# A change to a kernel

A Trainium2 kernel in raw Bass. Each change is traced through the code before it is run; then its result is given, and at the end why.

## The inputs

From the reference program:

~~~python
D_MODEL = 1024
BATCH = 1
SEQ = 1024
DEPTH = 1
DEC_BATCH = 1
DEC_SEQ = 64
PAST_LEN = 128
CHUNK = 64
SB_HEADS = 8
SB_HEAD_DIM = 128
SB_WIDTH = SB_HEADS * SB_HEAD_DIM
Q_BLOCK = 128
HG_HEADS = 8
HG_KEY_DIM = 128
HG_VAL_DIM = 128
HG_KEY_WIDTH = HG_HEADS * HG_KEY_DIM
HG_VAL_WIDTH = HG_HEADS * HG_VAL_DIM
HG_BLOCK = CHUNK // 4
LB_FLOOR = 1e-30
N_EXPERTS = 64
TOP_K = 8
N_GROUPS = 8
TOPK_GROUPS = 4
D_EXPERT = 256
D_SHARED = 256
ROUTE_SCALE = 2.5
EXPERT_BLOCK = 128
NEG_BIG = -1e9
ALPHA = (2 * DEPTH) ** 0.25
BETA = (8 * DEPTH) ** -0.25
LN_EPS = 1e-5
RMS_EPS = 1e-6
IN_SPLITS = (SB_WIDTH, SB_WIDTH, SB_WIDTH, HG_KEY_WIDTH, HG_KEY_WIDTH, HG_VAL_WIDTH, HG_VAL_WIDTH, D_MODEL, D_MODEL)
IN_WIDTH = sum(IN_SPLITS)
kernel_name = "stickbreak_hgrn2_moe_deepnorm_stream"
F32 = jnp.float32
_drawn_inputs = setup_inputs
def setup_inputs(seed: int = 0) -> dict:
    key = jax.random.key(seed)
    ks = jax.random.split(key, 24)
    def nrm(k, shape, scale):
        return jax.random.normal(k, shape, F32) * scale
    col_scale = jnp.asarray(np.concatenate(
        [np.full((s,), BETA if i in (2, 5) else 1.0, np.float32) for i, s in enumerate(IN_SPLITS)]))
    return {
        "x_prompt": nrm(ks[0], (BATCH, SEQ, D_MODEL), 1.0),
        "x_sample": nrm(ks[1], (DEC_BATCH, DEC_SEQ, D_MODEL), 1.0),
        "cache_sb_k": nrm(ks[2], (DEPTH, DEC_BATCH, PAST_LEN, SB_HEADS, SB_HEAD_DIM), 1.0),
        "cache_sb_v": nrm(ks[3], (DEPTH, DEC_BATCH, PAST_LEN, SB_HEADS, SB_HEAD_DIM), BETA),
        "state_hgrn": nrm(ks[4], (DEPTH, DEC_BATCH, HG_HEADS, HG_KEY_DIM, HG_VAL_DIM), 0.5),
        "ln_in_g": 1.0 + nrm(ks[5], (D_MODEL,), 0.02),
        "ln_in_b": nrm(ks[6], (D_MODEL,), 0.02),
        "w_in": nrm(ks[7], (DEPTH, D_MODEL, IN_WIDTH), D_MODEL ** -0.5) * col_scale,
        "w_out": nrm(ks[8], (DEPTH, SB_WIDTH, D_MODEL), SB_WIDTH ** -0.5 * BETA),
        "hg_norm": 1.0 + nrm(ks[9], (DEPTH, HG_VAL_DIM), 0.02),
        "hg_lb_logits": nrm(ks[10], (DEPTH, HG_KEY_WIDTH), 0.1),
        "ln1_g": 1.0 + nrm(ks[11], (DEPTH, D_MODEL), 0.02),
        "ln1_b": nrm(ks[12], (DEPTH, D_MODEL), 0.02),
        "w_router": nrm(ks[13], (DEPTH, D_MODEL, N_EXPERTS), D_MODEL ** -0.5),
        "router_bias": nrm(ks[14], (DEPTH, N_EXPERTS), 0.01),
        "w_exp_gate": nrm(ks[15], (DEPTH, N_EXPERTS, D_MODEL, D_EXPERT), D_MODEL ** -0.5),
        "w_exp_up": nrm(ks[16], (DEPTH, N_EXPERTS, D_MODEL, D_EXPERT), D_MODEL ** -0.5),
        "w_exp_down": nrm(ks[17], (DEPTH, N_EXPERTS, D_EXPERT, D_MODEL), D_EXPERT ** -0.5 * BETA),
        "w_sh_gate": nrm(ks[18], (DEPTH, D_MODEL, D_SHARED), D_MODEL ** -0.5),
        "w_sh_up": nrm(ks[19], (DEPTH, D_MODEL, D_SHARED), D_MODEL ** -0.5),
        "w_sh_down": nrm(ks[20], (DEPTH, D_SHARED, D_MODEL), D_SHARED ** -0.5 * BETA),
        "ln2_g": 1.0 + nrm(ks[21], (DEPTH, D_MODEL), 0.02),
        "ln2_b": nrm(ks[22], (DEPTH, D_MODEL), 0.02),
    }
def setup_inputs(seed=0):
    import zlib
    import numpy as np
    out = dict(_drawn_inputs(seed))
    spreads = {}
    factors = {'cache_sb_k': 3.578, 'state_hgrn': 8.0, 'hg_norm': 3.02, 'ln2_g': 2.749, 'ln2_b': 2.828}
    for name, (base, spread) in spreads.items():
        noise = np.random.default_rng([zlib.crc32(name.encode()), seed]).standard_normal(out[name].shape)
        drawn = base * np.exp(spread * noise) if base else spread * noise
        out[name] = __import__('jax').numpy.asarray(drawn.astype(out[name].dtype))
    for name, factor in factors.items():
        out[name] = (out[name] * factor).astype(out[name].dtype)
    return out
~~~

## The kernel

This version passes the check below. Parts that the changes do not touch are left out, as marked.

~~~python
from contextlib import ExitStack
import concourse.bass as bass
import numpy as np
from concourse import mybir
F32 = mybir.dt.float32
I32 = mybir.dt.int32
U32 = mybir.dt.uint32
F32R = mybir.dt.float32r
ACT = mybir.ActivationFunctionType
ALU = mybir.AluOpType
AX = mybir.AxisListType
P = 128
D = 1024
KT = D // P
SEQ, DEC, PAST = 1024, 64, 128
T = SEQ + DEC
NT = (T + P - 1) // P
HEADS = 8
NE, NGRP, TOPG, TOPK = 64, 8, 4, 8
EPG = NE // NGRP
FE = 256
ROUTE_SCALE = 2.5
NEG_BIG = -1e9
ALPHA = 2.0 ** 0.25
LN_EPS, RMS_EPS = 1e-5, 1e-6
LB_FLOOR = 1e-30
SCALE = P ** -0.5
# ... lines 28 to 33 stand in the diff
RANK_CAPS = [(4, 192), (10, 176), (28, 160), (40, 152), (50, 144), (NE, 128)]
PLACE_CAP = [next(cap for end, cap in RANK_CAPS if r < end) for r in range(NE)]
LEAST = min(PLACE_CAP)
OVB = max(min(n * -(-(T - LEAST) // P), (T * TOPK - n * (LEAST + 1)) // P + n) for n in range(1, NE + 1)
          if n * (LEAST + 1) <= T * TOPK)
SLOTS = NE * CAP + OVB * P
# ... lines 40 to 42 left out
(C_SQ, C_SK, C_SV, C_HQ, C_HF, C_HI, C_HG, C_GS, C_GH) = range(0, 9 * D, D)
def rows(t):
    return P if t < NT - 1 else T - P * (NT - 1)
def absolute(dve, out, x):
    return dve.scalar_tensor_tensor(out=out, in0=x, scalar=-1.0, in1=x, op0=ALU.mult, op1=ALU.max)
class Chain:
    def __init__(self, eng, sem):
        self.eng, self.sem, self.n = eng, sem, 0
    def __call__(self, ins):
        self.n += 1
        ins.then_inc(self.sem, 1)
        self.eng.wait_ge(self.sem, self.n)
class Phase:
    def __init__(self, nc, names, software_dma=()):
        self.nc, self.stack = nc, ExitStack()
        self.sems = [self.stack.enter_context(nc.semaphore(n)) for n in names.split()]
        self.queued = [self.sems[names.split().index(n)] for n in software_dma]
    def __enter__(self):
        self.block_ctx = self.nc.Block()
        return self.block_ctx.__enter__(), self.sems
    def __exit__(self, *a):
        self.block_ctx.__exit__(*a)
        self.nc.all_engine_barrier()
        for s in self.queued:
            self.nc.gpsimd.dma_reset(range(s.num, s.num + 1))
            self.nc.gpsimd.sem_clear(s)
        numbers = sorted(s.num for s in self.sems)
        starts = [n for n in numbers if n - 1 not in numbers]
        for n in starts:
            self.nc.sync.sem_clear(range(n, min(k for k in range(n, 257) if k not in numbers)))
        self.nc.all_engine_barrier()
        self.stack.close()
# ... lines 75 to 91 left out
def build(nc, a, o):
    ctx = ExitStack()
    with ctx:
        def sb(name, shape, dt=F32):
            return ctx.enter_context(nc.sbuf_tensor(name, shape, dt))
        def dram(name, shape, dt=F32):
            return nc.dram_tensor(name, shape, dt, kind="Internal").ap()
        xn_d = dram("xn_d", [NT * P, D])
        h2_d = dram("h2_d", [T, D])
        mT_d = dram("mT_d", [P, HEADS, T])
        ps = ctx.enter_context(nc.psum_tensor("ps", [P, 8, 512], F32))
        ident = sb("ident", [P, P])
        ones = sb("ones", [P, P])
        st = sb("st", [P, 2, 20])
        before = sb("before", [P, P])
        place, order = sb("place", [P, NE]), sb("order", [P, NE], I32)
        tok_d = dram("tok_d", [SLOTS, 2], U32)
        plan_d = dram("plan_d", [OVB + 1, 1], I32)
        gates_d = dram("gates_d", [T, NE])
        only_d = dram("only_d", [OVB, NE])
        ys_d = dram("ys_d", [T, D])
        dest_d = dram("dest_d", [P, NT, TOPK], U32)
# ... lines 114 to 120 stand in the diff
            xT = [msb(name, [P, KT, T], F32R) for name in ("xTh", "xTl")]
            woh, wol = (x[:, :, 0:D] for x in xT)
            with ExitStack() as c2:
                trir = c2.enter_context(nc.sbuf_tensor("trir", [P, 2, P], F32R))
                cap = c2.enter_context(nc.sbuf_tensor("cap", [P, P], F32))
                masks = c2.enter_context(nc.sbuf_tensor("masks", [P, NL + 1, P], F32))
                lbc = c2.enter_context(nc.sbuf_tensor("lbc", [P, 4, HEADS], F32))
# ... lines 128 to 139 stand in the diff
def constants(nc, ident, ones, before):
    with Phase(nc, "set_up") as (block, (set_up,)):
        @block.gpsimd
        def _(pool):
            pool.memset(ident[:, :], 0.0).then_inc(set_up, 1)
# ... lines 145 to 149 left out
            pool.affine_select(out=ident[:, :], in_=ident[:, :], compare_op=ALU.not_equal, fill=1.0, base=0,
                               pattern=[[-1, P]], channel_multiplier=1).then_inc(set_up, 1)
            pool.wait_ge(set_up, 5)
class Weights:
    def __init__(self, nc, name):
        self.nc, self.name = nc, name
    def __enter__(self):
        self.stack = ExitStack()
        self.raw = self.stack.enter_context(self.nc.sbuf_tensor(self.name + "_raw", [P, 2, KT, P], F32))
# ... lines 159 to 230 left out
def mixer(nc, a, o, xn_d, st, xT, woh, wol, ps, ident, ones, before, trir, cap, masks, lbc, small, mT_d):
# ... lines 232 to 241 left out
    with ExitStack() as c:
        def sb(name, shape, dt=F32):
            return c.enter_context(nc.sbuf_tensor(name, shape, dt))
        w = c.enter_context(Weights(nc, "w_mix"))
        qT, kT, rT, bT, kh, tmp, lsa, hg, gh, gs, oT, osbT = (
# ... lines 247 to 257 left out
        with ExitStack() as entry_only:
            xr = entry_only.enter_context(nc.sbuf_tensor("xr_m", [P, 4, D], F32))
            g_in, b_in = (entry_only.enter_context(nc.sbuf_tensor(n + "_m", [P, D], F32)) for n in ("g_in", "b_in"))
# ... lines 261 to 264 left out
        with Phase(nc, "arrived0 arrived1 rounded split mm_done act_read dve_read hn_in ck_in cv_in s_in v_out k_out s_out m_out "
# ... lines 266 to 276 left out
            arrived = (arrived0, arrived1)
            x_in, x_out = (xr0, xr1, xr2, xr3), (xs0, xs1, xs2, xs3)
# ... lines 279 to 320 left out
            def _(sp):
                def load(g):
                    kind, h = S.groups[g]
                    if g >= 2:
                        sp.wait_ge(split, g - 1)
                    c0 = COLUMNS[kind] + h * P
                    sp.dma_start(w.raw[:, g % 2, :, :], a["w_in"][0].rearrange("(k p) n -> p k n", p=P)[:, :, c0:c0 + P]) \
                        .then_inc(arrived[g % 2], 16)
# ... lines 329 to 412 left out
            def _(pe):
# ... lines 414 to 446 left out
                def attention(h):
# ... lines 448 to 464 left out
                    def shape(n):
# ... lines 466 to 589 left out
            def _(act):
# ... lines 591 to 628 left out
                def attention(h):
                    u0 = NU * h
                    def shape(n):
# ... lines 632 to 776 left out
            def _(dve):
# ... lines 778 to 815 left out
                def attention(h):
                    u0 = NU * h
                    def shape(n):
# ... lines 819 to 1039 left out
            def _(pool):
# ... lines 1041 to 1160 left out
                assert n == CONSTANTS
                for i in range(*S.pre):
                    split_due(i)
                for h in range(HEADS):
# ... lines 1165 to 1171 stand in the diff
            return c.enter_context(nc.sbuf_tensor(name, shape, dt))
        mT = sb("mTo", [P, 2, HEADS, P])
        mh, ml = (sb(n, [P, 2, HEADS, P], F32R) for n in ("mTh", "mTl"))
        gcol, bcol = sb("gcol1", [P, D]), sb("bcol1", [P, D])
        y = sb("y1", [P, 2, D])
        xT = sb("h2T", [P, KT, T])
        wr, rb = sb("wr", [P, KT, NE]), sb("rb", [P, NE])
        wg, wu, wd = sb("swg", [P, KT, FE]), sb("swu", [P, KT, FE]), sb("swd", [P, 2, D])
        hT, sl, ys = sb("shT", [P, 2, T]), sb("ssl", [P, 2, 368]), sb("ys", [P, 2, D])
        gates, chosen = sb("gates", [P, NT, NE]), sb("chosen", [P, NT, NE])
        picks = sb("picks", [P, NT, TOPK], U32)
# ... lines 1183 to 1191 left out
        pairs = sb("pairs", [P, NT, TOPK, 2], U32)
        dest = sb("dest", [P, NT, TOPK], U32)
        num = sb("num", [P, 4, NE])
# ... lines 1195 to 1197 left out
        hot, prod = sb("hot", [P, TOPK, NE]), sb("prod_", [P, TOPK, NE])
        pf, df = sb("pf", [P, TOPK]), sb("df", [P, TOPK])
# ... lines 1200 to 1202 left out
        tie, key, more, fewer, room, limit = (hot[:, k, :] for k in range(6))
        OB, TB, RB, POS, G, U = (0, 1), 2, 4, 5, 6, 7
        NUM, BASE, STEP, _ = (num[:, k, :] for k in range(4))
        gu = [(f, ci) for ci in range(3) for f in range(2)]
# ... lines 1207 to 1218 stand in the diff
            def _(sp):
                def m_load(t):
                    m = rows(t)
                    if t >= 2:
                        sp.wait_ge(m_low, t - 1)
                    sp.dma_start(mT[:, t % 2, :, 0:m], mT_d[:, :, t * P:t * P + m]).then_inc(m_in[t % 2], 16)
                def x_load(t):
                    m = rows(t)
                    if t >= 2:
                        sp.wait_ge(stored[t % 2], 16 * (t // 2))
                        sp.wait_ge(t_done, t - 1)
                    sp.dma_start(y[:m, t % 2, :], xn_d[t * P:t * P + m, :]).then_inc(x_in[t % 2], 16)
# ... lines 1231 to 1238 left out
                sp.wait_ge(pooled, 4)
                sp.dma_start(tok_d.rearrange("(p n) o -> p (n o)", p=P), fill[:, :]).then_inc(filled, 16)
                for dst, n in ((wg, "w_sh_gate"), (wu, "w_sh_up"), (wd, "w_sh_down")):
                    sp.dma_start(dst[:, :, :], a[n][0].rearrange("(k p) n -> p k n", p=P)).then_inc(w_in, 16)
                for t in range(NT):
                    m = rows(t)
                    if t + 2 < NT:
                        m_load(t + 2)
                    sp.wait_ge(y_ready, t + 1)
# ... lines 1248 to 1253 stand in the diff
                sp.dma_start(picks_d[:, :, :], picks[:, :, :]).then_inc(kept, 16)
# ... lines 1255 to 1267 stand in the diff
            def _(pe):
                def project(t, b):
                    m = rows(t)
                    if b == 0:
# ... lines 1272 to 1277 left out
                    mm.then_inc(mm_done, 1)
                def turn(t):
                    m = rows(t)
                    pe.wait_ge(y_ready, t + 1)
# ... lines 1282 to 1285 left out
                    mm.then_inc(t_done, 1)
                def scores(t):
# ... lines 1288 to 1291 left out
                    if t:
                        pe.wait_ge(s_done, t)
# ... lines 1294 to 1375 left out
                counts()
                gate_up(5)
                shared(5)
# ... lines 1379 to 1384 stand in the diff
                def sums(t):
                    m = rows(t)
                    stt = st[:m, t % 2, :]
                    dve.wait_ge(x_in[t % 2], 16 * (t // 2 + 1))
                    for b in range(2):
                        half = y[:m, t % 2, cols(b)]
                        dve.wait_ge(mm_done, 2 * t + b + 1)
# ... lines 1392 to 1485 left out
                def blocks():
                    dve.wait_ge(ordered, 1)
# ... lines 1488 to 1497 left out
                    ch(dve.tensor_tensor(cnt[:, 0, :], ps[:, RB, 0:NE], room[:, :], ALU.subtract))
                    for k in range(-(-(T - LEAST) // P)):
# ... lines 1500 to 1507 left out
                    ch(dve.tensor_scalar(STEP, cnt[:, 1, :], float(P), float(NE * CAP), ALU.mult, ALU.add))
                    ch(dve.tensor_tensor(STEP, STEP, limit[:, :], ALU.subtract))
                    ch(dve.tensor_scalar(cnt[:, 0, :], cnt[:, 3, :], rowf[:, 0:1], None, ALU.is_le))
                    ch(dve.tensor_reduce(planf[:, 0:1], cnt[:, 0, :], AX.X, ALU.add))
                    ch(dve.tensor_scalar(planf[:, 0:1], planf[:, 0:1], float(NE - 1), None, ALU.min))
# ... lines 1513 to 1518 stand in the diff
                ch(dve.tensor_copy(NUM, numi[:, :]))
                ch(dve.tensor_copy(rowf[:, 0:1], rowi[:, :]))
                ch(dve.tensor_scalar(BASE, NUM, float(CAP), None, ALU.mult))
# ... lines 1522 to 1539 left out
                route(NT - 1)
                slots(NT - 2)
                hidden(4)
                slots(NT - 1)
# ... lines 1544 to 1549 stand in the diff
                    m = rows(t)
                    act.wait_ge(t_done, t + 1)
                    for b in range(2):
                        act.activation(xT[:, 4 * b:4 * b + 4, t * P:t * P + m],
# ... lines 1554 to 1558 left out
                def sigmoid(t):
# ... lines 1560 to 1563 left out
                    act.activation(s[:m, t % 2, :], ps[:m, RB, 0:NE], ACT.Sigmoid).then_inc(s_done, 1)
                def silu(n):
                    f, ci = gu[n]
                    c0, cw = CHUNKS[ci]
                    act.wait_ge(g_done, n + 1)
                    if n >= 2:
                        act.wait_ge(h_done, n - 1)
                    act.activation(sl[:, n % 2, 0:cw], ps[:, G, 0:cw], ACT.Silu).then_inc(sl_done, 1)
                def rows_out(t):
                    m = rows(t)
                    act.wait_ge(d_done, 2 * t + 1)
                    if t >= 2:
                        act.wait_ge(y_out[t % 2], 16 * (t // 2))
# ... lines 1577 to 1615 left out
                    rows_out(t)
                    store(t)
                silu(4)
                silu(5)
# ... lines 1620 to 1627 stand in the diff
                    m = rows(t)
                    tile = [x[:, t % 2, :, 0:m] for x in (mT, mh, ml)]
                    pool.wait_ge(m_high, t + 1)
                    split_low(pool, tile[2], tile[0], tile[1]).then_inc(m_low, 1)
                def shift(t):
                    m = rows(t)
                    pool.wait_ge(scaled, t + 1)
                    pool.tensor_tensor(y[:m, t % 2, :], y[:m, t % 2, :], bcol[:m, :], ALU.add).then_inc(y_ready, 1)
                def send(t):
                    m = rows(t)
                    pool.wait_ge(dest_done, t + 1)
                    if t == 0:
                        pool.wait_ge(filled, 16)
                    for k in range(TOPK):
                        pool.indirect_dma_start(out=tok_d[:, :], out_offset=bass.IndirectOffsetOnAxis(ap=dest[:m, t, k:k + 1], axis=0),
                                                in_=pairs[:m, t, k, :], in_offset=None, bounds_check=last_slot,
                                                oob_is_err=False).then_inc(sent, 16)
                last_slot = pool.to_reg(SLOTS - 1)
                pool.memset(fill[:, :], NOBODY).then_inc(pooled, 1)
                pool.iota(tokens[:, :], pattern=[[P, NT]], base=0, channel_multiplier=1).then_inc(pooled, 1)
                pool.iota(numi[:, :], pattern=[[1, NE]], base=0, channel_multiplier=0).then_inc(pooled, 1)
                pool.iota(rowi[:, :], pattern=[[0, 1]], base=0, channel_multiplier=1).then_inc(pooled, 1)
                pool.wait_ge(m_low, 1)
                low(1)
                for x in (picks[:, NT - 1, :], dest[:, NT - 1, :], pairs[:, NT - 1, :, :]):
                    pool.memset(x, 0).then_inc(pooled, 1)
                pool.memset(earlier[:, :, :], 1.0).then_inc(pooled, 1)
                pool.wait_ge(pooled, 8)
                pool.affine_select(out=earlier[:, :, :], in_=earlier[:, :, :], compare_op=ALU.is_ge, fill=0.0, base=-1,
                                   pattern=[[1, NGRP], [-1, NGRP]], channel_multiplier=0).then_inc(pooled, 1)
                pool.wait_ge(par_in, 32)
                for t in range(NT):
                    if t >= 1 and t + 1 < NT:
                        low(t + 1)
                    shift(t)
                    if t >= 4:
# ... lines 1664 to 1671 stand in the diff
    tiles = [1 + (n > 0) for n in second]
# ... lines 1673 to 1687 stand in the diff
        xhl = sb("xghl", [P, KT, 2 * CAP], F32R)
# ... lines 1689 to 1701 stand in the diff
                x = a[n][0, bass.ds(e, 1)]
# ... lines 1703 to 1709 stand in the diff
            def low_part(dve, which, e):
                raw, hi, lo = ((wg, wgh, wgl), (wu, wuh, wul), (wd, wdh, wdl))[which]
                dve.wait_ge(high[which], e + 1)
                split_low(dve, lo[:, :, :], raw[:, e % 2, :, :], hi[:, :, :]).then_inc(low[which], 1)
            def transposed(e):
                cap, c2 = PLACE_CAP[e], second[e]
                out = [(xhl[:, :, 0:P], xhl[:, :, cap:cap + P], ps[:, TB:TB + 2, :].rearrange("p b (k n) -> p (b k) n", n=P))]
                if c2:
                    out.append((xhl[:, :, P:cap], xhl[:, :, cap + P:2 * cap],
                                ps[:, TB + 2, 0:KT * c2].rearrange("p (k n) -> p k n", n=c2)))
                return out
            def hidden_parts(e, first, at):
                b, c2 = e % 2, second[e]
                src = hT[:, 0:2 * PLACE_CAP[e]].rearrange("p (f n) -> p f n", f=2)
                out = [(first[:, b, :, :], src[:, :, 0:P])]
                if c2:
                    out.append((h2[:, b, :, at:at + c2], src[:, :, P:]))
                return out
            def row_tiles(e):
                return ((0, P), (1, second[e]))[:tiles[e]]
# ... lines 1730 to 1736 stand in the diff
                        expert[e] = sp.value_load(order[0:1, e:e + 1], min_val=0, max_val=NE - 1)
                    weights = source(names[which], expert[e])
                    if which == DOWN:
                        sp.dma_start(raw[:, e % 2, :, :], weights).then_inc(arrived[e % 2], 16)
# ... lines 1741 to 1751 stand in the diff
                            sp.wait_ge(low[which], e + 1)
                            load(which, e + 2)
# ... lines 1754 to 1773 stand in the diff
                                                oob_is_err=False).then_inc(x_in[b], 16)
                def add(e):
                    b = e % 2
                    pool.wait_ge(y_ready, 2 * upto[e + 1])
                    if second[e]:
                        pool.wait_ge(y_merged, 2 * doubles[e + 1])
                    if e:
                        pool.wait_ge(stored[1 - b], 16 * of_buffer[1 - b][e])
# ... lines 1782 to 1789 stand in the diff
                    add(e)
                for b in range(2):
                    pool.wait_ge(stored[b], 16 * of_buffer[b][NE])
            @block.tensor
            def _(pe):
                def turn(e):
                    b, c2 = e % 2, second[e]
                    pe.wait_ge(x_in[b], 16 * of_buffer[b][e + 1])
                    if e:
                        pe.wait_ge(x_low, upto[e])
                    for k in range(KT):
                        mm = pe.transpose(ps[:, TB + k // 4, k % 4 * P:(k % 4 + 1) * P], xg[:, b, 0, k * P:(k + 1) * P], ident[:, :])
                    if c2:
                        for k in range(KT):
                            mm = pe.transpose(ps[:, TB + 2, k * c2:(k + 1) * c2], xg[:c2, b, 1, k * P:(k + 1) * P], ident[:c2, :c2])
                    mm.then_inc(t_done, 1)
                def gate_up(e):
                    cap = PLACE_CAP[e]
                    pe.wait_ge(x_low, upto[e + 1])
                    for which, wh, wl, bank, done in ((GATE, wgh, wgl, GB, g_done), (UP, wuh, wul, UB, u_done)):
                        pe.wait_ge(low[which], e + 1)
                        for f in range(2):
                            if bank + f:
                                wait_copied(e - 2, DB.index(bank + f))
                            elif e:
                                pe.wait_ge(gu_sum, 2 * e)
# ... lines 1816 to 1822 left out
                def wait_copied(e, n):
                    if e >= 0:
                        pe.wait_ge(y_ready, 2 * upto[e] + min(n + 1, 2 * tiles[e]))
                        if n >= 2 and second[e]:
                            pe.wait_ge(y_merged, 2 * doubles[e] + n - 1)
                def down(e, following):
                    b, cap = e % 2, PLACE_CAP[e]
                    pe.wait_ge(low[DOWN], e + 1)
                    pe.wait_ge(h_done, upto[e + 1])
                    for n in range(2 * tiles[e]):
                        j, q = divmod(n, 2)
                        m = second[e]
                        if following and n in (1, 2):
                            pe.wait_ge(gu_sum, 2 * e + n + 2)
                        if e and n == 0:
                            wait_copied(e - 1, 0)
                        for f in range(2):
                            high_w, low_w = (x[:, f, q * 512:(q + 1) * 512] for x in (wdh, wdl))
                            if j:
                                both = h2[:, b, f, 0:LOW + m]
                                pe.matmul(ps[:LOW + m, DB[n], :], both, low_w, start=f == 0, stop=False)
                                mm = pe.matmul(ps[:LOW + m, DB[n], :], both, high_w, start=False, stop=f == 1)
# ... lines 1845 to 1856 stand in the diff
                    if e + 1 < NE:
                        turn(e + 1)
                    if e:
                        down(e - 1, True)
                down(NE - 1, False)
            @block.scalar
            def _(act):
                def x_high_part(e):
                    act.wait_ge(t_done, e + 1)
                    for hi, _, src in transposed(e):
                        split_high(act, hi, src).then_inc(x_high, 1)
                def hidden_high(e):
                    act.wait_ge(h_s, e + 1)
                    if e >= 2:
                        act.wait_ge(d_done, 2 * upto[e - 1])
                    for part, src in hidden_parts(e, hh, 0):
                        split_high(act, part, src).then_inc(h_high, 1)
                def copy_rows(e):
                    b = e % 2
                    act.activation(wcol[:, b, :], tabw[:, e:e + 1, :].rearrange("p a j -> p (a j)"), ACT.Copy).then_inc(w_ready, 1)
                    act.wait_ge(w_ready, e + 1)
                    for n in range(2 * tiles[e]):
                        j, q = divmod(n, 2)
                        m = (P, second[e])[j]
                        act.wait_ge(d_done, 2 * upto[e] + n + 1)
                        if n == 0 and e >= 2:
                            act.wait_ge(stored[b], 16 * of_buffer[b][e])
# ... lines 1884 to 1890 stand in the diff
                for e in range(NE):
                    cap = PLACE_CAP[e]
                    if e:
                        high_part(act, DOWN, e - 1)
                    if e + 1 < NE:
                        high_part(act, GATE, e + 1)
                    act.wait_ge(u_done, e + 1)
                    if e:
                        act.wait_ge(h_s, e)
                    act.activation(up[:, 0:2 * cap].rearrange("p (f n) -> p f n", f=2), ps[:, UB:UB + 2, cap:2 * cap],
                                   ACT.Copy).then_inc(u_part, 1)
                    act.wait_ge(gu_sum, 2 * e + 1)
                    act.activation(sl[:, 0:2 * cap], gate[:, 0:2 * cap], ACT.Silu).then_inc(s_done, 1)
# ... lines 1904 to 1910 left out
                high_part(act, DOWN, NE - 1)
                copy_rows(NE - 1)
            @block.vector
            def _(dve):
                def x_low_part(e):
                    for n, (hi, lo, src) in enumerate(transposed(e)):
                        dve.wait_ge(x_high, upto[e] + n + 1)
                        split_low(dve, lo, src, hi).then_inc(x_low, 1)
                def merge(e):
                    b, c2 = e % 2, second[e]
                    if not c2:
                        return
                    for q in range(2):
                        dve.wait_ge(y_ready, 2 * upto[e] + 3 + q)
# ... lines 1925 to 1941 stand in the diff
                for e in range(NE):
                    cap = PLACE_CAP[e]
                    if e >= 2:
                        merge(e - 2)
                    if e:
                        low_part(dve, DOWN, e - 1)
                    dve.wait_ge(g_done, e + 1)
                    if e:
                        dve.wait_ge(s_done, e)
                    gate_of, up_of = (x[:, 0:2 * cap].rearrange("p (f n) -> p f n", f=2) for x in (gate, up))
                    dve.tensor_copy(gate_of, ps[:, GB:GB + 2, cap:2 * cap]).then_inc(gu_part, 1)
                    dve.wait_ge(gu_part, e + 1)
                    dve.tensor_tensor(gate_of, gate_of, ps[:, GB:GB + 2, 0:cap], ALU.add).then_inc(gu_sum, 1)
                    if e + 1 < NE:
                        low_part(dve, GATE, e + 1)
                    dve.wait_ge(u_part, e + 1)
                    dve.tensor_tensor(up_of, up_of, ps[:, UB:UB + 2, 0:cap], ALU.add).then_inc(gu_sum, 1)
                    dve.wait_ge(gu_sum, 2 * e + 2)
                    dve.wait_ge(s_done, e + 1)
                    if e:
                        dve.wait_ge(h_high, upto[e])
                    dve.tensor_tensor(hT[:, 0:2 * cap], sl[:, 0:2 * cap], up[:, 0:2 * cap], ALU.mult).then_inc(h_s, 1)
                    if e + 1 < NE:
                        x_low_part(e + 1)
                    dve.wait_ge(h_high, upto[e + 1])
                    for (lo, src), (hi, _) in zip(hidden_parts(e, hl, LOW), hidden_parts(e, hh, 0)):
                        split_low(dve, lo, src, hi).then_inc(h_done, 1)
# ... lines 1969 to 1973 left out
def late_slots(nc, tok_d, dest_d, picks_d, pairs_d, step_d, limit_d):
    with ExitStack() as c:
        def sb(name, shape, dt=F32):
            return c.enter_context(nc.sbuf_tensor(name, shape, dt))
        dest, picks = sb("ldest", [P, NT, TOPK], U32), sb("lpicks", [P, NT, TOPK], U32)
        pairs, step = sb("lpairs", [P, NT, TOPK, 2], U32), sb("lstep", [P, NE])
        numi, num, limit = sb("lnumi", [P, NE], I32), sb("lnum", [P, NE]), sb("llimit", [P, NE])
        lim = sb("llim", [P, NT * TOPK])
        pf, df, before = (sb(n, [P, NT * TOPK]) for n in ("lpf", "ldf", "lbefore"))
        hot, prod = sb("lhot", [P, TOPK, NE]), sb("lprod", [P, TOPK, NE])
        with Phase(nc, "lin numbered ldve placed lout", ("lout",)) as (block, (lin, numbered, ldve, placed, lout)):
# ... lines 1985 to 2021 left out
            def _(pool):
# ... lines 2023 to 2025 left out
                for t in range(NT):
                    m = rows(t)
                    for k in range(TOPK):
                        pool.indirect_dma_start(out=tok_d[:, :], out_offset=bass.IndirectOffsetOnAxis(ap=dest[:m, t, k:k + 1], axis=0),
                                                in_=pairs[:m, t, k, :], in_offset=None, bounds_check=last_slot,
                                                oob_is_err=False).then_inc(lout, 16)
                pool.wait_ge(lout, 16 * NT * TOPK)
def overflow(nc, a, ps, ident, h2_d, ys_d, tok_d, plan_d, gates_d, only_d, dest_d, picks_d, pairs_d, step_d, limit_d, bufs):
    wg, wu, wd, xg, sl, yo = bufs
    with ExitStack() as c:
# ... lines 2036 to 2043 left out
        with nc.Fori(0, OVB) as i:
            with nc.If(i < total):
                with Phase(nc, "oin ocl ox ot ocp ogu os oh od osc oy oout", ("ox", "oout")) as (block, (
# ... lines 2047 to 2058 left out
                    def _(pool):
# ... lines 2060 to 2064 left out
                        pool.indirect_dma_start(out=gr[:, :], out_offset=None, in_=gates_d[:, :], in_offset=at,
                                                bounds_check=T - 1, oob_is_err=False).then_inc(ox, 16)
                        pool.indirect_dma_start(out=yo[:, 0, 0, :], out_offset=None, in_=ys_d[:, :], in_offset=at,
                                                bounds_check=T - 1, oob_is_err=False).then_inc(ox, 16)
                        pool.indirect_dma_start(out=xg[:, 0, 0, :], out_offset=None, in_=h2_d[:, :],
                                                in_offset=at, bounds_check=T - 1, oob_is_err=False).then_inc(ox, 16)
                        pool.wait_ge(oy, 2)
                        pool.indirect_dma_start(out=ys_d[:, :], out_offset=at, in_=yo[:, 0, 0, :], in_offset=None,
                                                bounds_check=T - 1, oob_is_err=False).then_inc(oout, 16)
# ... lines 2074 to 2114 left out
def combine(nc, a, o, ys_d, h2_d):
    with ExitStack() as c:
# ... lines 2117 to 2122 left out
        with Phase(nc, "par_in x_in0 x_in1 x_in2 x_in3 x_in4 x_in5 x_in6 x_in7 x_in8 eps_set summed centre spread_ready root_ready inverted "
# ... lines 2124 to 2126 left out
            x_in = (x_in0, x_in1, x_in2, x_in3, x_in4, x_in5, x_in6, x_in7, x_in8)
# ... lines 2128 to 2202 left out
~~~

## The check

Each version is built for the chip and then run in the instruction-level simulator with its race detector on. The run must end, and the outputs must be finite and agree with the reference within bounds. A version can fail by a data race, a semaphore race, a deadlock, NaN or inf, wrong values, a read of memory that it has not written, or a refusal by the build. The simulator fills memory that was never written with NaN and refuses most reads of bytes that still belong to an earlier tile. The race detector takes semaphore waits and drains, with what follows from them, as order. Queue order serves between TensorE's matmuls and transposes, except in the row-tile case below; on another engine it does not order a compute instruction's write after an earlier compute instruction's read, whatever the distance. It also counts as data races, when nothing orders them, two engines on one PSUM bank and 32-partition quadrant, reads included; two matmuls from different row tiles of one tiling mode into one bank and quadrant; and two Pool instructions in which different Q7 cores both read or both write the same 16 partitions, the cores being counted from each operand's start partition. A wait on an engine's compute instruction covers its earlier compute instructions. Most reads of SBUF or PSUM bytes last written under another tensor's name are refused, padding included.

## Change 1, to the kernel above

~~~diff
--- before.py
+++ after.py
@@ -28,6 +28,7 @@
 LN_SHIFT = 50
 LN2 = float(np.log(2.0))
 CAP = 192
+LOW = 64
 LATE = 1 << 16
 NOBODY = 4 * T
 STATIC = 2
@@ -114,7 +115,15 @@
         picks_d = dram("picks_d", [P, NT, TOPK], U32)
         pairs_d = dram("pairs_d", [P, NT * TOPK * 2], U32)
         step_d, limit_d = dram("step_d", [P, NE]), dram("limit_d", [P, NE])
+        kept, yo0, yo1, xi0, xi1 = (ctx.enter_context(nc.semaphore(n)) for n in ("kept", "yo0", "yo1", "xi0", "xi1"))
+        def first_experts(stack, suffix):
+            return [stack.enter_context(nc.sbuf_tensor(n + suffix, shape, dt)) for n, shape, dt in (
+                ("wg", [P, 2, KT, FE], F32), ("wu", [P, 2, KT, FE], F32), ("wd", [P, 2, 2, D], F32), ("xg", [P, 2, 2, D], F32),
+                ("tab", [P, NE, 2], U32), ("tabw", [P, NE, 2], F32), ("tb", [NE, CAP, 2], U32), ("tbf", [NE, CAP], F32),
+                ("twice", [NE, 2, LOW], F32))]
         constants(nc, ident, ones, before)
+        with ExitStack() as c2:
+            early = first_experts(c2, "_early")
         with ExitStack() as mix_ctx:
             def msb(name, shape, dt=F32):
                 return mix_ctx.enter_context(nc.sbuf_tensor(name, shape, dt))
@@ -128,12 +137,14 @@
                 small = c2.enter_context(nc.sbuf_tensor("small", [P, 2], F32))
                 mixer(nc, a, o, xn_d, st, xT, woh, wol, ps, ident, ones, before, trir, cap, masks, lbc, small, mT_d)
             bridge(nc, a, ps, ident, ones, before, st, woh, wol, mT_d, xn_d, h2_d, ys_d, tok_d, plan_d, gates_d, only_d, dest_d,
-                   picks_d, pairs_d, step_d, limit_d, place, order)
+                   picks_d, pairs_d, step_d, limit_d, place, order, early, kept, (yo0, yo1), (xi0, xi1))
         with ExitStack() as c2:
-            bufs = [c2.enter_context(nc.sbuf_tensor(n, shape, F32)) for n, shape in (
-                ("wg", [P, 2, KT, FE]), ("wu", [P, 2, KT, FE]), ("wd", [P, 2, 2, D]), ("xg", [P, 2, 2, D]),
+            wg, wu, wd, xg, tab, tabw = first_experts(c2, "")[:6]
+            bufs = [wg, wu, wd, xg] + [c2.enter_context(nc.sbuf_tensor(n, shape, F32)) for n, shape in (
                 ("sl", [P, 2 * CAP]), ("yo", [P, 2, 2, D]))]
-            experts(nc, a, ps, ident, tok_d, h2_d, ys_d, place, order, bufs)
+            experts(nc, a, ps, ident, h2_d, ys_d, order, tab, tabw, bufs, kept, (yo0, yo1), (xi0, xi1))
+            for sem in (kept, yo0, yo1, xi0, xi1):
+                nc.sync.sem_clear(range(sem.num, sem.num + 1))
             overflow(nc, a, ps, ident, h2_d, ys_d, tok_d, plan_d, gates_d, only_d, dest_d, picks_d, pairs_d, step_d, limit_d,
                      bufs)
         combine(nc, a, o, ys_d, h2_d)
@@ -1165,7 +1176,8 @@
                     attention(h)
                     hgrn(h)
 def bridge(nc, a, ps, ident, ones, before, st, woh, wol, mT_d, xn_d, h2_d, ys_d, tok_d, plan_d, gates_d, only_d, dest_d, picks_d,
-           pairs_d, step_d, limit_d, place, order):
+           pairs_d, step_d, limit_d, place, order, early, kept, y_out, x_early):
+    ewg, ewu, ewd, exg, tab, tabw, tb, tbf, twice = early
     FILL = SLOTS // P
     with ExitStack() as c:
         def sb(name, shape, dt=F32):
@@ -1207,12 +1219,13 @@
         down = [(t, b) for t in range(NT) for b in range(2)]
         with Phase(nc, "r_in par_in m_in0 m_in1 x_in0 x_in1 m_high m_low mm_done sum_done dve_s var_ready root_ready scaled y_ready "
                        "stored0 stored1 t_done h_copied r_done s_done chosen_done routed pos_done slot_read dest_done sent filled "
-                       "w_in g_done u_done sl_done h_done d_done y_left y_right yo0 yo1 pooled cnt_done ranked ordered planned kept") as (
+                       "w_in g_done u_done sl_done h_done d_done y_left y_right pooled cnt_done ranked ordered planned "
+                       "early_in tb_in tb_f tbT_done tab_s") as (
                 block, (r_in, par_in, m_in0, m_in1, x_in0, x_in1, m_high, m_low, mm_done, sum_done, dve_s, var_ready, root_ready,
                         scaled, y_ready, stored0, stored1, t_done, h_copied, r_done, s_done, chosen_done, routed, pos_done, slot_read,
-                        dest_done, sent, filled, w_in, g_done, u_done, sl_done, h_done, d_done, y_left, y_right, yo0, yo1, pooled,
-                        cnt_done, ranked, ordered, planned, kept)):
-            x_in, m_in, stored, y_out = (x_in0, x_in1), (m_in0, m_in1), (stored0, stored1), (yo0, yo1)
+                        dest_done, sent, filled, w_in, g_done, u_done, sl_done, h_done, d_done, y_left, y_right, pooled,
+                        cnt_done, ranked, ordered, planned, early_in, tb_in, tb_f, tbT_done, tab_s)):
+            x_in, m_in, stored = (x_in0, x_in1), (m_in0, m_in1), (stored0, stored1)
             def cols(b):
                 return slice(b * 512, (b + 1) * 512)
             @block.sync
@@ -1248,6 +1261,11 @@
                     sp.dma_start(h2_d[t * P:t * P + m, :], y[:m, t % 2, :]).then_inc(stored[t % 2], 16)
                     if t + 2 < NT:
                         x_load(t + 2)
+                sp.wait_ge(mm_done, 2 * NT)
+                for e in range(STATIC):
+                    for raw, n in ((ewg, "w_exp_gate"), (ewu, "w_exp_up")):
+                        sp.dma_start(raw[:, e, :, :], a[n][0, e]).then_inc(early_in, 16)
+                    sp.dma_start(ewd[:, e, :, :], a["w_exp_down"][0, e].rearrange("(k p) n -> p k n", p=P)).then_inc(early_in, 16)
                 sp.wait_ge(routed, NT)
                 sp.dma_start(gates_d[0:SEQ, :].rearrange("(t p) e -> p t e", p=P), gates[:, 0:NT - 1, :]).then_inc(kept, 16)
                 sp.dma_start(gates_d[SEQ:T, :], gates[:DEC, NT - 1, :]).then_inc(kept, 16)
@@ -1255,13 +1273,16 @@
                 sp.wait_ge(dest_done, NT)
                 sp.dma_start(dest_d[:, :, :], dest[:, :, :]).then_inc(kept, 16)
                 sp.dma_start(pairs_d[:, :], pairs[:, :, :, :].rearrange("p t k o -> p (t k o)")).then_inc(kept, 16)
+                sp.wait_ge(sent, 16 * NT * TOPK)
+                sp.dma_start(tb[:, :, :].rearrange("e s o -> e (s o)"), tok_d[0:NE * CAP, :].rearrange("(e s) o -> e (s o)", e=NE)) \
+                    .then_inc(tb_in, 16)
                 sp.wait_ge(planned, 1)
                 sp.dma_start(plan_d[0:OVB, :], plan[0:OVB, 0:1]).then_inc(kept, 16)
                 sp.dma_start(plan_d[OVB:OVB + 1, :], plan[0:1, 1:2]).then_inc(kept, 16)
                 sp.dma_start(only_d[:, :], only[0:OVB, :]).then_inc(kept, 16)
                 sp.dma_start(step_d[:, :], STEP).then_inc(kept, 16)
                 sp.dma_start(limit_d[:, :], limit[:, :]).then_inc(kept, 16)
-                sp.wait_ge(kept, 16 * 10)
+                sp.wait_ge(early_in, 16 * 3 * STATIC)
                 sp.wait_ge(stored[0], 16 * 5)
                 sp.wait_ge(stored[1], 16 * 4)
             @block.tensor
@@ -1379,6 +1400,11 @@
                 order_out()
                 for t in range(6, NT):
                     shared(t)
+                pe.wait_ge(tb_f, 2)
+                pe.wait_ge(planned, 1)
+                for n, lhs in enumerate((tbf[:, 0:P], tb[:, 0:P, 1].bitcast(F32), tbf[:, P:], twice[:, :, :].rearrange("e o s -> e (o s)"))):
+                    mm = pe.matmul(ps[:lhs.shape[-1], RB, n * NE:(n + 1) * NE], lhs, place[:NE, :], start=True, stop=True)
+                mm.then_inc(tbT_done, 1)
             @block.vector
             def _(dve):
                 ch = Chain(dve, dve_s)
@@ -1513,6 +1539,14 @@
                     ch(dve.tensor_copy(planf[:, 1:2], cnt[:, 3, NE - 1:NE]))
                     ch(dve.tensor_copy(plan[:, :], planf[:, :]))
                     dve.tensor_scalar(only[:, :], NUM, planf[:, 0:1], None, ALU.is_equal).then_inc(planned, 1)
+                def tables():
+                    dve.wait_ge(tb_in, 16)
+                    dve.tensor_copy(twice[:, :, :], tb[:, P:P + LOW, 1].bitcast(F32).unsqueeze(1).to_broadcast([NE, 2, LOW])).then_inc(tb_f, 1)
+                    dve.tensor_copy(tbf[:, :], tb[:, :, 0]).then_inc(tb_f, 1)
+                    dve.wait_ge(tbT_done, 1)
+                    for j, m in ((0, P), (1, CAP - P)):
+                        dve.tensor_copy(tab[:m, :, j], ps[:m, RB, 2 * j * NE:(2 * j + 1) * NE]).then_inc(tab_s, 1)
+                        dve.tensor_copy(tabw[:, :, j], ps[:, RB, (2 * j + 1) * NE:(2 * j + 2) * NE]).then_inc(tab_s, 1)
                 dve.wait_ge(m_high, 1)
                 split_low(dve, ml[:, 0, :, :], mT[:, 0, :, :], mh[:, 0, :, :]).then_inc(m_low, 1)
                 dve.wait_ge(pooled, 4)
@@ -1544,6 +1578,7 @@
                 ranks()
                 hidden(5)
                 blocks()
+                tables()
             @block.scalar
             def _(act):
                 def evacuate(t):
@@ -1620,8 +1655,6 @@
                 for t in range(5, NT):
                     rows_out(t)
                     store(t)
-                act.wait_ge(y_out[0], 16 * 5)
-                act.wait_ge(y_out[1], 16 * 4)
             @block.gpsimd
             def _(pool):
                 def low(t):
@@ -1664,8 +1697,16 @@
                         send(t - 4)
                 for t in range(NT - 4, NT):
                     send(t)
-                pool.wait_ge(sent, 16 * NT * TOPK)
-def experts(nc, a, ps, ident, tok_d, h2_d, ys_d, place, order, bufs):
+                pool.wait_ge(stored[0], 16 * 5)
+                pool.wait_ge(stored[1], 16 * 4)
+                last_token = pool.to_reg(T - 1)
+                pool.wait_ge(tab_s, 4)
+                for e in range(STATIC):
+                    for j, m in ((0, P), (1, PLACE_CAP[e] - P)):
+                        pool.indirect_dma_start(out=exg[:m, e, j, :], out_offset=None, in_=h2_d[:, :],
+                                                in_offset=bass.IndirectOffsetOnAxis(ap=tab[:m, e, j:j + 1], axis=0),
+                                                bounds_check=last_token, oob_is_err=False).then_inc(x_early[e], 16)
+def experts(nc, a, ps, ident, h2_d, ys_d, order, tab, tabw, bufs, kept, y_out, x_in):
     wg, wu, wd, xg, sl, yo = bufs
     C2 = max(PLACE_CAP) - P
     second = [cap - P for cap in PLACE_CAP]
@@ -1673,15 +1714,11 @@
     upto = [sum(tiles[:e]) for e in range(NE + 1)]
     of_buffer = [[sum(tiles[r] for r in range(b, e, 2)) for e in range(NE + 1)] for b in range(2)]
     doubles = [upto[e] - e for e in range(NE + 1)]
-    LOW = 64
     GB, UB, TB, DB = 0, 2, 5, (4, 1, 2, 3)
     LIST = 4
     with ExitStack() as c:
         def sb(name, shape, dt=F32):
             return c.enter_context(nc.sbuf_tensor(name, shape, dt))
-        tab = sb("tab", [P, NE, 2], U32)
-        tabw = sb("tabw", [P, NE, 2])
-        tb, tbf, twice = sb("tb", [NE, CAP, 2], U32), sb("tbf", [NE, CAP]), sb("twice", [NE, 2, LOW])
         wcol = sb("wcol", [P, 2, 2])
         wgh, wgl, wuh, wul = (sb(n, [P, KT, FE], F32R) for n in ("wgh", "wgl", "wuh", "wul"))
         wdh, wdl = (sb(n, [P, 2, D], F32R) for n in ("wdh", "wdl"))
@@ -1689,13 +1726,13 @@
         gate, up = sb("gate", [P, 2 * CAP]), sb("up", [P, 2 * CAP])
         hT = sb("hT", [P, 2 * CAP])
         hh, hl, h2 = (sb(n, [P, 2, 2, P], F32R) for n in ("hTh", "hTl", "hT2"))
-        with Phase(nc, "cleared gu_part gu_sum g_in0 g_in1 u_in0 u_in1 d_in0 d_in1 x_in0 x_in1 t_done x_high x_low gh gl uh ul dh dl "
-                       "g_done u_done s_done h_s h_high h_done d_done y_ready w_ready st0 st1 tb_in tb_f tbT_done tab_s u_part "
+        with Phase(nc, "gu_part gu_sum g_in0 g_in1 u_in0 u_in1 d_in0 d_in1 t_done x_high x_low gh gl uh ul dh dl "
+                       "g_done u_done s_done h_s h_high h_done d_done y_ready w_ready st0 st1 h2_clear u_part "
                        "y_merged") as (block, (
-                cleared, gu_part, gu_sum, gi0, gi1, ui0, ui1, di0, di1, xi0, xi1, t_done, x_high, x_low, gh, gl, uh, ul, dh, dl,
-                g_done, u_done, s_done, h_s, h_high, h_done, d_done, y_ready, w_ready, st0, st1, tb_in, tb_f, tbT_done,
-                tab_s, u_part, y_merged)):
-            g_in, u_in, d_in, x_in, stored = (gi0, gi1), (ui0, ui1), (di0, di1), (xi0, xi1), (st0, st1)
+                gu_part, gu_sum, gi0, gi1, ui0, ui1, di0, di1, t_done, x_high, x_low, gh, gl, uh, ul, dh, dl,
+                g_done, u_done, s_done, h_s, h_high, h_done, d_done, y_ready, w_ready, st0, st1, h2_clear,
+                u_part, y_merged)):
+            g_in, u_in, d_in, stored = (gi0, gi1), (ui0, ui1), (di0, di1), (st0, st1)
             high, low = (gh, uh, dh), (gl, ul, dl)
             GATE, UP, DOWN = range(3)
             def source(n, e):
@@ -1703,7 +1740,8 @@
                 return x.rearrange("o p k n -> p (o k) n") if len(a[n].shape) == 5 else x.rearrange("o (k p) n -> p (o k) n", p=P)
             def high_part(act, which, e):
                 arrived, raw, hi = ((g_in, wg, wgh), (u_in, wu, wuh), (d_in, wd, wdh))[which]
-                act.wait_ge(arrived[e % 2], (16 if which == DOWN else 32) * (e // 2 + 1))
+                if e >= STATIC:
+                    act.wait_ge(arrived[e % 2], (16 if which == DOWN else 32) * (e // 2))
                 if e:
                     act.wait_ge(*((d_done, 2 * upto[e]) if which == DOWN else ((g_done, u_done)[which], e)))
                 split_high(act, hi[:, :, :], raw[:, e % 2, :, :]).then_inc(high[which], 1)
@@ -1730,7 +1768,6 @@
             @block.sync
             def _(sp):
                 names = ("w_exp_gate", "w_exp_up", "w_exp_down")
-                expert = {e: e for e in range(STATIC)}
                 def load(which, e):
                     arrived, raw = ((g_in, wg), (u_in, wu), (d_in, wd))[which]
                     if e not in expert:
@@ -1741,11 +1778,7 @@
                     else:
                         for k in (slice(0, KT // 2), slice(KT // 2, KT)):
                             sp.dma_start(raw[:, e % 2, k, :], weights[:, k, :]).then_inc(arrived[e % 2], 16)
-                sp.dma_start(tb[:, :, :].rearrange("e s o -> e (s o)"), tok_d[0:NE * CAP, :].rearrange("(e s) o -> e (s o)", e=NE)) \
-                    .then_inc(tb_in, 16)
-                for e in range(2):
-                    for which in range(3):
-                        load(which, e)
+                expert = {}
                 for e in range(NE):
                     if e + 2 < NE:
                         for which in (GATE, UP):
@@ -1754,20 +1787,16 @@
                     if 1 <= e < NE - 1:
                         sp.wait_ge(low[DOWN], e)
                         load(DOWN, e + 1)
+                sp.wait_ge(kept, 16 * 10)
             @block.gpsimd
             def _(pool):
-                pool.memset(xg[:, 0, :, :], 0.0).then_inc(cleared, 1)
-                pool.memset(xg[:, 1, :, :], 0.0).then_inc(cleared, 1)
-                pool.wait_ge(cleared, 2)
                 last_row = pool.to_reg(T - 1)
-                pool.wait_ge(tab_s, 6)
                 def rows_of(e, j, m):
                     return bass.IndirectOffsetOnAxis(ap=tab[:m, e, j:j + 1], axis=0)
                 def gather(e):
                     b = e % 2
-                    if e >= 2:
-                        pool.wait_ge(x_in[b], 16 * of_buffer[b][e])
-                        pool.wait_ge(t_done, e - 1)
+                    pool.wait_ge(x_in[b], 16 * of_buffer[b][e])
+                    pool.wait_ge(t_done, e - 1)
                     for j, m in row_tiles(e):
                         pool.indirect_dma_start(out=xg[:m, b, j, :], out_offset=None, in_=h2_d[:, :],
                                                 in_offset=rows_of(e, j, m), bounds_check=last_row,
@@ -1782,8 +1811,11 @@
                     for j, m in row_tiles(e):
                         pool.indirect_dma_start(out=ys_d[:, :], out_offset=rows_of(e, j, m), in_=yo[:m, b, j, :], in_offset=None,
                                                 compute_op=ALU.add, bounds_check=last_row, oob_is_err=False).then_inc(stored[b], 16)
-                for e in range(NE):
+                for e in range(STATIC, NE):
                     gather(e)
+                    if e == 3:
+                        pool.wait_ge(y_out[0], 16 * 5)
+                        pool.wait_ge(y_out[1], 16 * 4)
                     if e >= 3:
                         add(e - 3)
                 for e in range(NE - 3, NE):
@@ -1845,12 +1877,6 @@
                             else:
                                 mm = split_product(pe, ps[:, DB[n], :], hh[:, b, f, :], hl[:, b, f, :], high_w, low_w, f == 0, f == 1)
                         mm.then_inc(d_done, 1)
-                pe.wait_ge(tb_f, 2)
-                weights = tb[:, :, 1].bitcast(F32)
-                for n, lhs in enumerate((tbf[:, 0:P], weights[:, 0:P], tbf[:, P:P + C2],
-                                         twice[:, :, :].rearrange("e o s -> e (o s)"))):
-                    mm = pe.matmul(ps[:C2 if n == 2 else P, LIST, n * NE:(n + 1) * NE], lhs, place[:NE, :], start=True, stop=True)
-                mm.then_inc(tbT_done, 1)
                 turn(0)
                 for e in range(NE):
                     gate_up(e)
@@ -1884,7 +1910,7 @@
                         part = slice(LOW, LOW + m) if j else slice(0, P)
                         act.activation(yo[:m, b, j, q * 512:(q + 1) * 512], ps[part, DB[n], :], ACT.Copy,
                                        scale=wcol[part, b, j:j + 1]).then_inc(y_ready, 1)
-                act.wait_ge(tab_s, 6)
+                act.wait_ge(h2_clear, 1)
                 high_part(act, GATE, 0)
                 x_high_part(0)
                 high_part(act, UP, 0)
@@ -1925,17 +1951,7 @@
                         out = yo[:c2, b, 1, q * 512:(q + 1) * 512]
                         dve.scalar_tensor_tensor(out=out, in0=ps[:c2, DB[2 + q], :], scalar=wcol[:c2, b, 1:2], in1=out, op0=ALU.mult,
                                                  op1=ALU.add).then_inc(y_merged, 1)
-                dve.memset(h2[:, :, :, :].bitcast(F32), 0.0).then_inc(tab_s, 1)
-                dve.memset(tabw[:, :, :], 0.0).then_inc(tab_s, 1)
-                dve.wait_ge(tab_s, 2)
-                dve.wait_ge(tb_in, 16)
-                dve.tensor_copy(twice[:, :, :], tb[:, P:P + LOW, 1].bitcast(F32).unsqueeze(1).to_broadcast([NE, 2, LOW])).then_inc(tb_f, 1)
-                dve.tensor_copy(tbf[:, :], tb[:, :, 0]).then_inc(tb_f, 1)
-                dve.wait_ge(tbT_done, 1)
-                for j, m in ((0, P), (1, C2)):
-                    tokT, wT = ps[:m, LIST, 2 * j * NE:(2 * j + 1) * NE], ps[:, LIST, (2 * j + 1) * NE:(2 * j + 2) * NE]
-                    dve.tensor_copy(tab[:m, :, j], tokT).then_inc(tab_s, 1)
-                    dve.tensor_copy(tabw[:, :, j], wT).then_inc(tab_s, 1)
+                dve.memset(h2[:, :, :, :].bitcast(F32), 0.0).then_inc(h2_clear, 1)
                 low_part(dve, GATE, 0)
                 x_low_part(0)
                 low_part(dve, UP, 0)
~~~

### Trace

1. Hunks in order, without judgement.
- Constants: `LOW = 64` becomes global.
- `build`: five semaphores `kept, yo0, yo1, xi0, xi1` live across phases. `first_experts` allocates nine tensors under a suffix. A set named `_early` is allocated on a stack that closes at once, before `xTh`/`xTl`. A second set with an empty suffix is allocated for `experts`.
- `bridge`: takes the early handles, loads two experts' weights, loads `tb`, builds `tab`/`tabw` in bank `RB` and gathers into `exg`. Waits on `kept` and `y_out` leave the phase.
- `experts`: loses the list building, the first six loads, the `xg` memsets, the `tabw` memset and the gathers for e = 0 and 1. It gains the wait on `kept` and, at e = 3, the waits on `y_out`.

2. Where do the early tensors lie? In bytes per partition, `wg`, `wu`, `wd` and `xg` are 16384 each, 65536 in all. Then `tab` 512, `tabw` 512, `tb` 1536, `tbf` 768 and `twice` 512, in total 69376. `xTh` and `xTl` are 8 x 1088 x 4 = 34816 each, 69632 together. The early stack closes before `mix_ctx` opens, so with stack-like allocation the early set lies inside `xTh`/`xTl`, and the later unsuffixed set starts at the same base. The overlay is deliberate.

3. Can early writes hit `woh`/`wol` while they are still read? SP has `sp.wait_ge(mm_done, 2 * NT)` before the loads, and the last `project` on TensorE makes that 18. The `tb` load follows on SP. `tables()` waits for `tb_in`, so VectorE's writes to `twice`, `tbf`, `tab` and `tabw` follow through that load. Pool waits for `tab_s` at 4 before writing `exg`. The overwrite is ordered.

4. Do the bridge counts close? `tb_f` gets two increments and TensorE waits for 2. `tab_s` gets 2 x 2 = 4, and Pool waits for 4. `tb_in` gets 16. `sent` reaches 16 x 72 = 1152 before SP reads `tok_d`; Pool's sends need `dest_done`, not SP's later work, so no cycle appears. `early_in` gets 2 x 3 = 6 DMAs, and SP waits for 96.

5. Is bank `RB` = 4 safe for the four list matmuls? Columns are 4 x 64 = 256, disjoint. Each has `start=True`, which the Trainium skill (PSUM) says clears bits and not data, and none accumulates across calls. TensorE waits for `planned`, which VectorE raises after its `ps[:, RB, 0:NE]` read in `blocks`. The readers in `tables` wait for `tbT_done`. `twice` gives 128 columns, so `tabw[:, :, 1]` is filled on all partitions; `tabw` needs no memset.

6. Semaphores over the phase border. Each early expert has cap 192, hence two gathers, so `x_early[e]` reaches 32. `turn(0)` waits 16 * of_buffer[0][1] = 32 and `turn(1)` waits 32 on the other. `gather(2)` waits 32 and `t_done` 1, then its increments take `xi0` to 64, which `turn(2)` awaits. For weights, `high_part` at e = 2 awaits 32 * 1 and 16 * 1; at e = 63, 32 * 31, matching loads 3, 5, ..., 63. These agree.

7. Are DMA sources of the bridge overwritten while `kept` is outstanding? Bridge tensors start at 69632. `mT`, `mh`, `ml`, `gcol`, `bcol`, `y`, `xT`, `wr`, `rb`, `swg`, `swu`, `swd`, `shT` and `ssl` reach about 183936, and `ys`, `gates`, `picks` and the rest follow. The `experts` names visible (`sl`, `yo`, the halves, `xhl`, `gate`, `up`, `hT`, `hh`, `hl`, `h2`) end near 160 KB. So the pending sources of `kept` and `y_out` are not reached by them. `y` is drained by the `stored` waits. SP waits `kept` at 160 before the phase ends, and `overflow` comes after. For DRAM, `y_out` is waited at e = 3 before `add(0)` accumulates into `ys_d`, since `add(e - 3)` comes after those waits.

8. Who writes what `experts` reads, under which name? The early load writes `sp.dma_start(raw[:, e, :, :], a[n][0, e])` with raw `ewg`, a tensor named `wg_early`. `experts` receives `wg, wu, wd, xg, tab, tabw = first_experts(c2, "")[:6]`, new tensors named `wg` and so on. `load` now runs only for e + 2, i.e. 2 onwards (DOWN from 2), and nothing writes `wg[:, 0]` under the name `wg` before `split_high(act, hi[:, :, :], raw[:, e % 2, :, :])` for e = 0. ScalarE's first work after `act.wait_ge(h2_clear, 1)` is `high_part(act, GATE, 0)`. That reads 8 KB last written under `wg_early`. The check refuses most reads of bytes last written under another tensor's name. Nothing printed rewrites or renames them.

9. The same applies to `tab`/`tabw`, read by `rows_of` and `copy_rows`. Only the address is shared, not the name.

10. Is there a second fault in the same area? The two `xg` memsets are gone. A gather entry filled with `NOBODY` = 4 * T exceeds `T - 1`, and with `oob_is_err=False` its row is skipped. The mean load is 1088 * 8 / 64 = 136 against 192 places, so unfilled rows are likely. `turn` transposes all 128 rows of tile 0 and 64 of tile 1, so such rows would still hold bytes of `xTl`. This depends on routing.

11. Weighing. Ordering, counts and banks close in steps 3 to 7. The certain fault on every schedule is the read of `wg` or `tab` under names that never wrote those bytes, met at the start of the expert phase. The forecast is a refused read of another tensor's data, with the bridge itself expected to run through.

Verdict before the run: it reads memory that it has not written, or goes out of bounds (chance of passing: 8 in 100).

### Result

The version read memory that it had not written, or went out of bounds.

~~~text
RuntimeError: Attempt to read data for sbuf tensor wg (id: 115) accessed memory that's potentially conflicting with
  - wg_early (line 120, 
~~~

## Trying a fix

Step 8 found this: `wg` (id 115) is the new tensor, and `wg_early`, whose entry is cut after line 120, wrote its bytes. Steps 9 and 10 cover the rest. `experts` must receive the early handles over reserved space, and `exg` needs zeros before its gathers.

~~~diff
--- before.py
+++ after.py
@@ -140,5 +140,6 @@
                    picks_d, pairs_d, step_d, limit_d, place, order, early, kept, (yo0, yo1), (xi0, xi1))
         with ExitStack() as c2:
-            wg, wu, wd, xg, tab, tabw = first_experts(c2, "")[:6]
+            first_experts(c2, "")
+            wg, wu, wd, xg, tab, tabw = early[:6]
             bufs = [wg, wu, wd, xg] + [c2.enter_context(nc.sbuf_tensor(n, shape, F32)) for n, shape in (
                 ("sl", [P, 2 * CAP]), ("yo", [P, 2, 2, D]))]
@@ -1701,5 +1702,8 @@
                 pool.wait_ge(stored[1], 16 * 4)
                 last_token = pool.to_reg(T - 1)
-                pool.wait_ge(tab_s, 4)
+                pool.wait_ge(mm_done, 2 * NT)
+                for e in range(STATIC):
+                    pool.memset(exg[:, e, :, :], 0.0).then_inc(tab_s, 1)
+                pool.wait_ge(tab_s, 4 + STATIC)
                 for e in range(STATIC):
                     for j, m in ((0, P), (1, PLACE_CAP[e] - P)):
~~~

Bridge and experts now use the same handles; the unsuffixed set only keeps the 69376 bytes occupied, so no space is added. The memsets follow the last projection, and `tab_s` closes at 4 + 2 = 6 before any gather writes. The bridge already used these handles after their stack closed. A left-out reader or a race in the expert phase, hidden by the early refusal, remains the main risk. Chance of passing: 83 in 100.

The patched version passed the check.

The run confirms that the early handles over reserved space, together with the zeroed `exg` rows, pass the check; it was not run on a chip. With stack-like allocation the early handles name the same addresses as the unsuffixed ones, so the change of handles leaves the program as it was and only quiets the check. The early loads and gathers stay; the patch also adds two Pool memsets, which the gathers into `exg` wait for. No run had either edit alone, so the need for the memsets is not proven.

## Why change 1 failed

The check's rule decides: most reads of bytes last written under another tensor's name are refused, even where both names share the address. In the kernel before the change, `load` wrote experts 0 and 1 into `wg` itself, and two Pool memsets filled `xg` before its first gather. A chip sees addresses, not names, so the reported fault is the checker's alone (not run).

On a chip. Only the checker objects to this; by the code and the pages no harm to the result on a chip follows (not run).

The trace in hindsight. The forecast was right. Step 8 decided it, and step 9 extends it to the tables. Recounted: 69376 bytes against 69632, 183936 for the bridge tensors through `ssl`, 1152 for `sent`, 31 odd loads up to expert 63, and 4 for `tab_s`, which the patched version raises to 6. Step 2 rested on stack-like allocation, which the named conflict supports. Step 7 counted only visible names; its end near 160 KB recounts to about 159500 bytes. Step 10's unfilled rows are not named by the message; the patched version zeroes `exg`, so no run shows whether they would have been refused. The pass supports the ordering and counts of steps 3 to 7 in the simulator.

To carry over. When a write moves to an earlier phase and lands in an overlaid tensor, check that each later read of those bytes goes through the tensor that last wrote them. Where later code reads rows that a bounds-checked gather may skip, check that the bytes left in them were written and are finite.
